# A change to a kernel

A Trainium2 kernel in raw Bass. Each change is traced through the code before it is run; then its result is given, and at the end why.

## The inputs

From the reference program:

~~~python
D_MODEL = 1024
BATCH = 1
SEQ = 512
DEPTH = 1
DEC_BATCH = 8
DEC_SEQ = 8
PAST_LEN = 2048
PAGE_SIZE = 128
A_GROUPS = ((128, 1), (512, 4), (2048, 16))
A_HEADS = 4
A_HEAD_DIM = 128
A_QKV = len(A_GROUPS) * A_HEADS * A_HEAD_DIM
A_OUT = A_HEADS * A_HEAD_DIM
Q_BLOCK = 128
R_HEADS = 4
R_KEY_DIM = 128
R_VAL_DIM = 256
R_QK = R_HEADS * R_KEY_DIM
R_V = R_HEADS * R_VAL_DIM
R_CHUNK = 128
ROPE_BASE = 10000.0
EPS = 1e-5
NEG_INF = -1e30
DEEPNORM_ALPHA = (2 * DEPTH) ** 0.25
DEEPNORM_BETA = (8 * DEPTH) ** -0.25
SPLIT_SIZES = (A_QKV, A_QKV, A_QKV, A_OUT, R_QK, R_QK, R_V, R_V, D_MODEL, D_MODEL)
D_IN = sum(SPLIT_SIZES)
SPLIT_POINTS = tuple(int(s) for s in np.cumsum(SPLIT_SIZES)[:-1])
kernel_name = 'dilated_retention_hybrid_step'
_drawn_inputs = setup_inputs
def setup_inputs(seed: int = 0) -> dict:
    key = jax.random.key(seed)
    ks = jax.random.split(key, 16)
    f32 = jnp.float32
    x_prompt = jax.random.normal(ks[0], (BATCH, SEQ, D_MODEL), f32)
    x_sample = jax.random.normal(ks[1], (DEC_BATCH, DEC_SEQ, D_MODEL), f32)
    caches = [jax.random.normal(ks[2 + g], (DEC_BATCH, min(w, PAST_LEN), 2, A_HEADS, A_HEAD_DIM), f32)
              for g, (w, _) in enumerate(A_GROUPS)]
    state_ret = 0.5 * jax.random.normal(ks[5], (DEC_BATCH, R_HEADS, R_KEY_DIM, R_VAL_DIM), f32)
    offs = np.concatenate([[0], np.cumsum(SPLIT_SIZES)])
    col_scale = np.ones((D_IN,), np.float32)
    col_scale[offs[2]:offs[3]] = DEEPNORM_BETA
    col_scale[offs[6]:offs[7]] = DEEPNORM_BETA
    w_in = jax.random.normal(ks[6], (D_MODEL, D_IN), f32) * (D_MODEL ** -0.5) * jnp.asarray(col_scale)
    w_pa = jax.random.normal(ks[7], (A_OUT, D_MODEL), f32) * (A_OUT ** -0.5) * DEEPNORM_BETA
    w_pb = jax.random.normal(ks[8], (R_V, D_MODEL), f32) * (R_V ** -0.5) * DEEPNORM_BETA
    w_o = jax.random.normal(ks[9], (D_MODEL, D_MODEL), f32) * (D_MODEL ** -0.5) * DEEPNORM_BETA
    gn_g = 1.0 + 0.02 * jax.random.normal(ks[10], (R_V,), f32)
    ln_g = 1.0 + 0.02 * jax.random.normal(ks[11], (D_MODEL,), f32)
    ln_b = 0.02 * jax.random.normal(ks[12], (D_MODEL,), f32)
    return {'x_prompt': x_prompt, 'x_sample': x_sample,
            'cache_kv_w128': caches[0], 'cache_kv_w512': caches[1], 'cache_kv_w2048': caches[2],
            'state_ret': state_ret,
            'w_in': w_in, 'w_pa': w_pa, 'w_pb': w_pb, 'w_o': w_o,
            'gn_g': gn_g, 'ln_g': ln_g, 'ln_b': ln_b}
def setup_inputs(seed=0):
    import zlib
    import numpy as np
    out = dict(_drawn_inputs(seed))
    spreads = {}
    factors = {}
    for name, (base, spread) in spreads.items():
        noise = np.random.default_rng([zlib.crc32(name.encode()), seed]).standard_normal(out[name].shape)
        drawn = base * np.exp(spread * noise) if base else spread * noise
        out[name] = jnp.asarray(drawn.astype(out[name].dtype))
    for name, factor in factors.items():
        out[name] = (out[name] * factor).astype(out[name].dtype)
    return out
~~~

## The kernel

This version passes the check below. Parts that the changes do not touch are left out, as marked.

~~~python
import math
from contextlib import ExitStack
import numpy as np
import concourse.bass as bass
from concourse import mybir
F32 = mybir.dt.float32
F32R = mybir.dt.float32r
ALU = mybir.AluOpType
ACT = mybir.ActivationFunctionType
AX = mybir.AxisListType
P = 128
D_MODEL, D_IN = 1024, 10240
KT_N = D_MODEL // P
SEQ, DEC_B, DEC_T = 512, 8, 8
NS = DEC_B * DEC_T
NTOK = NS + SEQ
QBLK = SEQ // P
TT = QBLK + 1
# ... lines 19 to 21 left out
G, H, DH = 3, 4, 128
RH, RK, RV = 4, 128, 256
A_QKV, A_OUT = G * H * DH, H * DH
OFF_Q, OFF_K, OFF_V = 0, A_QKV, 2 * A_QKV
OFF_ZA = 3 * A_QKV
# ... lines 27 to 32 left out
SCALE = DH ** -0.5
# ... lines 34 to 36 left out
MASKED = -1e32
CW = 256
# ... lines 39 to 42 left out
C0_C = C0_B + RH * B_CH
C0_O = C0_C + KT_N * C_CH
# ... lines 45 to 70 stand in the diff
PROB_GROUP = (4, 5, 6, 8)
_W = [("ident", P), ("slopes", 12), ("cos", TT * 64), ("sin", TT * 64), ("dmats", RH * NS), ("bias", COLS), ("kdec", RH * TT),
# ... lines 73 to 79 left out
def shape_constants():
    c = np.zeros((P, NCONST + RH * NHEAD), np.float32)
    per_head = c[:, NCONST:].reshape(P, RH, 2, P)
    def put(name, a):
        o, w = COL[name]
        c[0:a.shape[0], o:o + w] = np.asarray(a, np.float32).reshape(a.shape[0], w)
    put("ident", np.eye(P))
# ... lines 87 to 93 stand in the diff
        idx = (m, 4 * m + q % 4, 16 * m + q)
        for g, (w, d) in enumerate(GROUPS):
            dist = w + q - idx[g]
# ... lines 97 to 106 stand in the diff
    frac = np.arange(64, dtype=f32) * (f32(1) / f32(63))
    inv = (f32(1) / (10000.0 ** frac.astype(np.float64)).astype(f32)).astype(f32)
# ... lines 109 to 121 left out
    ds = j[None, :] - j[:, None]
# ... lines 123 to 145 left out
STATE_AT = (0, 4, 2, 6)
# ... lines 147 to 155 left out
        self.eng, self.sem, self.base, self.n, self.turn, self.per = eng, sem, 0, 0, None, 0
    def enter(self, turn, per):
        self.base, self.turn, self.per, self.n = self.base + self.n, turn, per, 0
    def leave(self, turns):
        assert self.n == self.per, f"links per turn: {self.n}, not {self.per}"
        self.base, self.turn, self.n = self.base + turns * self.per, None, 0
    def after(self, ins):
        ins.then_inc(self.sem, 1)
        self.n += 1
        v = self.base + self.n
        self.eng.wait_ge(self.sem, v if self.turn is None else self.turn * self.per + v)
def bass_hybrid_step(nc, x_prompt, x_sample, cache128, cache512, cache2048, state_ret, w_in, w_pa, w_pb, w_o,
                     gn_t, ln_g, ln_b, consts, dist_tab,
                     y_prompt, y_sample, kv128_p, kv512_p, kv2048_p, ret_p, kv128_s, kv512_s, kv2048_s, ret_s):
    caches = (cache128, cache512, cache2048)
    kv_p = (kv128_p, kv512_p, kv2048_p)
    kv_s = (kv128_s, kv512_s, kv2048_s)
    with ExitStack() as ctx:
        def sb(name, shape, dt=F32, scope=ctx):
            return scope.enter_context(nc.sbuf_tensor(name, shape, dt))
        def sem(name):
            return ctx.enter_context(nc.semaphore(name))
        bank = [ctx.enter_context(nc.psum_tensor(f"bank{b}", [P, 512], F32)) for b in range(8)]
# ... lines 179 to 190 left out
        def const(name, parts=P):
            o, w = COL[name]
            return con[0:parts, o:o + w]
# ... lines 194 to 198 left out
        qts = sb("qts", [P, H * G * NS], F32, scope_ab)
# ... lines 200 to 203 left out
        scope_a = ExitStack()
# ... lines 205 to 211 left out
        on = sb("on", [P, QBLK, DH], F32, scope_a)
        sg = sb("sg", [P, 2, HALF], F32, scope_a)
        nd = sb("nd", [P, sum(ND_W)], F32, scope_a)
        nmax = sb("nmax", [P, QBLK], F32, scope_a)
# ... lines 216 to 230 stand in the diff
        vr = sb("vr", [P, TT, RV], F32, scope_b)
# ... lines 232 to 234 left out
        krt = sb("krt", [P, SEQ], F32, scope_b)
        qdm = sb("qdm", [P, DEC_B * NS], F32, scope_b)
# ... lines 237 to 245 stand in the diff
        pm = sb("pm", [P, VTILES * TURNED], F32, scope_b)
        vown = sb("vown", [P, H * DH], F32, scope_b)
# ... lines 248 to 250 left out
        half = sb("half", [P, TT], F32, scope_b)
# ... lines 252 to 286 left out
        unit_free = sem("unit_free")
        gate_sig = sem("gate_sig")
        gate_free = sem("gate_free")
        tg_done = sem("tg_done")
# ... lines 291 to 296 left out
        o_read = sem("o_read")
# ... lines 298 to 302 left out
        a_end, b_end = sem("a_end"), sem("b_end")
        slot_in = [sem(f"slot_in{s}") for s in range(3)]
        key_in = sem("key_in")
        vown_in = sem("vown_in")
        far_in = sem("far_in")
        far_turned, far_row, far_prod, far_summed = sem("far_turned"), sem("far_row"), sem("far_prod"), sem("far_summed")
        far_out, far_free, far_back = sem("far_out"), sem("far_free"), sem("far_back")
        key_copied, key_used = sem("key_copied"), sem("key_used")
        v_used = [sem(f"v_used{s}") for s in range(3)]
# ... lines 312 to 331 left out
        y_stored, copied = sem("y_stored"), sem("copied")
# ... lines 333 to 338 left out
        def settle(eng):
            eng.sem_inc(passed, 1)
        @block.sync
        def _(sp):
# ... lines 343 to 347 left out
            def columns(c, offs, width, which=(0, 1)):
                for s in which:
                    dst = wraw[s].rearrange("p (k n) -> p k n", n=CW)
                    src = w_in.rearrange("(k p) n -> p k n", p=P)[:, 4 * s:4 * s + 4, :]
# ... lines 352 to 368 left out
            def rows(g, b, lo, n):
                w = GROUPS[g][0]
# ... lines 371 to 406 stand in the diff
            stage_a(0, False, True)
# ... lines 408 to 411 left out
            def head_constants(r):
# ... lines 413 to 421 stand in the diff
                    columns(c, (r * RK + OFF_QR, r * RK + OFF_KR), RK)
# ... lines 423 to 447 stand in the diff
                    w = GROUPS[g][0]
                    src = kv_s[g][bass.ds(r * 2 + x, 1), w - DEC_T:w, 1, :, :].rearrange("b t h d -> (b t) (h d)")
                    sp.dma_start(vown[g * DEC_T:(g + 1) * DEC_T, :], src).then_inc(vown_in, 16)
# ... lines 451 to 504 left out
            def out_chunk(c, n):
                src = w_o.rearrange("(k p) n -> p k n", p=P)
                for s in range(2):
                    dst = wraw[s][:, :].rearrange("p (k n) -> p k n", n=CW)
# ... lines 509 to 515 stand in the diff
                else:
# ... lines 517 to 523 left out
            for n in range(1, 4):
                out_chunk(C0_O + n, n)
                if n == 1:
                    sp.wait_ge(br_free, 4 + 4 * KT_N)
                    sp.dma_start(z[:, 0:QBLK, :], x_prompt[0].rearrange("(t p) d -> p t d", p=P)).then_inc(z_in, 16)
                    sp.dma_start(z[0:NS, QBLK, :], x_sample.rearrange("b t d -> (b t) d")).then_inc(z_in, 16)
# ... lines 530 to 536 stand in the diff
            tt = pool.tensor_tensor
# ... lines 538 to 542 left out
            def store_kv(h, which):
                done = k_stored if which == 0 else v_stored
                for g in range(G):
                    w = GROUPS[g][0]
                    o = (which * G + g) * DH
                    if which == 0 or g == 0:
                        lo = QBLK - 1 if g == 0 else 0
                        dst = kv_p[g][0].rearrange("(t p) c h d -> p t c h d", p=P)[:, :, which, bass.ds(h, 1), :]
                        pool.dma_start(dst.rearrange("p t h d -> p t (h d)"), kv[:, lo:QBLK, o:o + DH]).then_inc(done, 16)
                    else:
                        for a in range(2):
                            dst = kv_p[g][0].rearrange("(j p a) c h d -> p j a c h d", p=P, a=2)[:, :, a, which, bass.ds(h, 1), :]
                            pool.dma_start(dst.rearrange("p j h d -> p j (h d)"), kv[:, 2 * a:2 * a + 2, o:o + DH]).then_inc(done, 16)
                    dst = kv_s[g][:, w - DEC_T:w, which, bass.ds(h, 1), :].rearrange("b t h d -> b t (h d)")
                    src = ks[:, g * DH:(g + 1) * DH] if which == 0 else vn[:, g * DH:(g + 1) * DH]
                    pool.dma_start(dst, src).then_inc(done, 16)
# ... lines 559 to 571 stand in the diff
                pool.wait_ge(v_stored, h * 128 + 128)
# ... lines 573 to 587 stand in the diff
            x1, x2 = (qk[:, :, :].rearrange("p t (c e) -> p t c e", c=2)[:, :, :, 64 * n:64 * n + 64] for n in range(2))
# ... lines 589 to 592 left out
            def rotation(r):
                pool.wait_ge(unit_free, r * B_UNITS + (3 + U_B + 5))
# ... lines 595 to 649 left out
        def _(pe):
            def turn(out, in_):
                k = in_.shape[0]
                return pe.transpose(out, in_, ident[0:k, 0:k])
# ... lines 654 to 712 left out
            def attention_head(h, begun=0):
# ... lines 714 to 725 left out
                def scores(bi):
                    pe.wait_ge(score_free, h * QBLK + (bi + 1))
                    half, a = bi // 2, bi % 2
                    q = 2 * a * P + half * P
                    for g in range(G):
                        lo = half * P if g == 0 else 2 * a * P
# ... lines 732 to 735 left out
                def probs_by_key(bi, lo=0, hi=12):
# ... lines 737 to 739 left out
                    for x in range(lo, min(nb, hi)):
# ... lines 741 to 744 left out
                        if x % 4 == 3 or x == nb - 1:
                            last.then_inc(tg_done, 1)
# ... lines 747 to 753 stand in the diff
                        if x % 4 == 0:
# ... lines 755 to 766 left out
                def value_unit(u):
# ... lines 768 to 772 left out
                    lo = NS + t // 2 + 2 * P * (t % 2)
# ... lines 774 to 779 left out
                pe.wait_ge(unit_free, h * A_UNITS + (3 + 10))
                for g in range(2):
                    b = group_free(g)
                    for t in range(QBLK):
                        last = turn(b[:, t * P:(t + 1) * P], kv[:, t, g * DH:(g + 1) * DH])
# ... lines 785 to 790 stand in the diff
                last.then_inc(tg_done, 1)
# ... lines 792 to 795 left out
                last.then_inc(tg_done, 1)
                chunk_ready(h * A_CH + 3)
                for u in (14, 15, 16):
                    q2_za_unit(u)
# ... lines 800 to 806 stand in the diff
                scores(0)
# ... lines 808 to 845 left out
                pe.wait_ge(tg_free[b], TB_B + 1)
# ... lines 847 to 862 stand in the diff
            def retention_head(r, last_head):
                def value_unit(n):
# ... lines 865 to 887 stand in the diff
                            at = OWN_AT + g * DEC_T
                            last = pe.matmul(bank[4][quad(h), at:at + DEC_T], qm[:, o:o + DEC_T], kown[:, n:n + DEC_T],
                                             start=True, stop=True)
                    last.then_inc(cs_done, 1)
                def cached_probs(x):
                    pe.wait_ge(co_read, r * 2 + (x + 1))
# ... lines 894 to 900 stand in the diff
                def cached_output(x):
                    pe.wait_ge(cp_read, r * 2 + (x + 1))
                    settle(pe)
                    for i in range(VTILES):
                        if i == TILES:
                            pe.wait_ge(vown_in, r * (2 * 16 * G) + 16 * G * (x + 1))
                        for n, (lo, hi) in enumerate(SLOTS):
                            if i == lo:
                                pe.wait_ge(slot_in[n], r * 64 + (32 * x + 32))
# ... lines 910 to 1020 left out
# ... lines 1021 to 1028 stand in the diff
                output_group(0)
# ... lines 1030 to 1038 left out
                for e in range(2):
                    b = group(14 + e)
# ... lines 1041 to 1048 stand in the diff
                    settle(pe)
                    turn(b[:, 0:NS], ro[0:NS, QBLK, e * P:(e + 1) * P]).then_inc(rt_done, 1)
                if last_head:
                    first_gate(1, KT_N // 2)
            def sample_values(n, r):
# ... lines 1054 to 1061 stand in the diff
            for b in range(2):
                pe.wait_ge(rt_free[b], RH * 9 + 1)
            pe.wait_ge(co_read, 2 * RH + 1)
            pe.matmul(bank[7][:, 0:1], ident, ident[:, 0:1], start=True, stop=True).then_inc(b_end, 1)
            pe.wait_ge(b_end, 4)
            def feature_tile(f, begun=0):
# ... lines 1068 to 1072 left out
                for u in range(4):
# ... lines 1074 to 1077 left out
                    hi, lo, k0, n = (oah, oal, 0, H) if u < 2 else (ybh, ybl, H, 2 * RH)
# ... lines 1079 to 1100 left out
        def _(act):
# ... lines 1102 to 1120 left out
            def attention_head(h):
# ... lines 1122 to 1137 left out
                def next_high(j):
                    at = (-4, 0, 5, 10, 14, 18)[(j + 1) % 6]
                    more = 27 if j == 5 else 0
                    high(h * A_CH + (j + 1), (j + 1) % 2,
                         lambda: act.wait_ge(unit_done, h * A_UNITS + (UD + at + more)))
                next_high(0)
# ... lines 1144 to 1154 stand in the diff
                exponential(1)
# ... lines 1156 to 1169 left out
            def at(a, o, *dims):
                a = a[:, o:o + 1]
                return bass.AP(tensor=a.tensor, offset=a.offset, ap=[a.ap[0], *[list(d) for d in dims]])
            def queries(r, x):
                act.wait_ge(cs_done, r * 2 + (x + 1))
                settle(act)
                b = bass.ds(r * 2 + x, 1)
# ... lines 1177 to 1197 stand in the diff
                def rows(x):
                    act.wait_ge(rows_max, r * 2 + (x + 1))
                    act.activation(srow[:, :], srow[:, :], ACT.Exp, bias=smx[:, 0:1], accum_out=smx[:, 1:2])\
                        .then_inc(rows_exp, 1)
                def cached_output(x):
                    act.wait_ge(v_done, r * 2 + (x + 2))
                    act.activation(srow[:, 0:P], bank[4][:, 0:DH], ACT.Copy).then_inc(co_copied, 1)
# ... lines 1205 to 1211 stand in the diff
                act.activation(qrt[:, :], bank[7][:, :], ACT.Copy).then_inc(qrt_done, 1)
# ... lines 1213 to 1219 stand in the diff
                if not last:
                    queries(r + 1, 0)
                    high(r * B_CH + (C0_B + 3), 1, used_b(10))
                cached_output(1)
# ... lines 1224 to 1236 stand in the diff
            act.sem_inc(b_end, 1)
            act.wait_ge(b_end, 4)
            act.activation(oah[:, :, :].rearrange("p k n -> p (k n)"), oa[:, :], ACT.Copy).then_inc(split_h, 1)
            for e in range(2):
                act.activation(ybh[:, RH * e:RH * (e + 1), :].rearrange("p k n -> p (k n)"),
                               yb[:, e * RH * NTOK:(e + 1) * RH * NTOK], ACT.Copy).then_inc(split_h, 1)
# ... lines 1243 to 1268 left out
        def _(dve):
# ... lines 1270 to 1289 left out
            def attention_head(h):
                def unit(u):
                    dve.wait_ge(unit_done, h * A_UNITS + (UD + u + 1))
                    return bank[unit_bank(u)]
                def group(n):
                    dve.wait_ge(tg_done, h * A_TG + (TD + n + 1))
                    return bank[6 + n % 2]
                def queries(u, g, s):
# ... lines 1298 to 1306 stand in the diff
                    if s == 0:
                        dve.tensor_scalar(q[:, 0:j, :], b[:, NS:HALF].rearrange("p (j a) -> p j a", a=2), SCALE, None,
                                          ALU.mult).then_inc(unit_free, 1)
                    else:
                        dve.tensor_scalar(q[:, j:2 * P, :], b[:, 0:HALF].rearrange("p (j a) -> p j a", a=2), SCALE, None,
                                          ALU.mult).then_inc(unit_free, 1)
# ... lines 1313 to 1335 left out
                def softmax(bi):
# ... lines 1337 to 1342 left out
                    for g in range(G):
                        n = BLOCKS[bi][g] * P
                        table = bi % 2 if g == 0 else g + 1
                        end = ND_O[table] + ND_W[table]
# ... lines 1347 to 1360 left out
                def output(bi):
                    dve.wait_ge(exp_done, h * QBLK + (bi + 1))
                    own.after(dve.reciprocal(rinv[:, bi:bi + 1], rsum[:, bi:bi + 1]))
# ... lines 1364 to 1369 stand in the diff
                    for t in range(TT):
# ... lines 1371 to 1385 stand in the diff
                def za(n):
                    silu(16 + n, n, oa[:, bass.ds(h * NTOK + n * HALF, HALF)])
                def zr(n):
# ... lines 1389 to 1432 stand in the diff
                    o = oa[:, bass.ds(h * NTOK + (NS + 2 * n * P), 2 * P)].rearrange("p (j a) -> p j a", a=2)
                    tt(o, b[:, 0:2 * P].rearrange("p (a j) -> p j a", a=2), o, ALU.mult).then_inc(tg_free[n % 2], 1)
# ... lines 1435 to 1458 left out
            def retention_head(r, last):
# ... lines 1460 to 1462 left out
                def at(a, o, *dims):
                    a = a[:, o:o + 1]
                    return bass.AP(tensor=a.tensor, offset=a.offset, ap=[a.ap[0], *[list(d) for d in dims]])
                def rows(x):
                    dve.wait_ge(cs_done, r * 2 + (x + 2))
                    settle(dve)
                    tt(srow[:, 0:FAR_AT], bank[4][:, 0:FAR_AT], const("bias")[:, 0:FAR_AT], ALU.add)
# ... lines 1470 to 1476 stand in the diff
                    settle(dve)
# ... lines 1478 to 1482 left out
                    dve.tensor_copy(at(pm[0:OWN, :], TILES * TURNED, (DEC_T, H), (1, DEC_T)),
                                    at(bank[5][0:OWN, :], 3 * P, (QUAD, H), (1, DEC_T))).then_inc(cp_read, 1)
# ... lines 1485 to 1717 left out
~~~

## The check

Each version is built for the chip and then run in the instruction-level simulator with its race detector on. The run must end, and the outputs must be finite and agree with the reference within bounds. A version can fail by a data race, a semaphore race, a deadlock, NaN or inf, wrong values, a read of memory that it has not written, or a refusal by the build. The simulator fills memory that was never written with NaN and refuses most reads of bytes that still belong to an earlier tile.

## Change 1, to the kernel above

~~~diff
--- before.py
+++ after.py
@@ -45,26 +45,23 @@
 ZR_UNIT = 23
 A_UNITS = 27
 B_UNITS = 10
-A_TG, B_TG = 12, 10
+A_TG, B_TG = 12, 2
 U_B = H * A_UNITS
 TG_B = TD + H * A_TG
 TB_B = H * A_TG // 2
 A_COPY_B = 5
-D_COPY_B = A_COPY_B - 2
 QUAD = P // H
 TURNED = H * DEC_T
-KTILES, TILES = 5, 13
-KEYT = 3
+TILES = 13
 VTILES = TILES + 1
 OWN = G * DEC_T
-OWN_AT, FAR_AT = 2 * P, 2 * P + OWN
-COLS = FAR_AT + P
-Q_VARIANTS = G + 4
+OWN_AT, FAR_AT = P, P + OWN
+COLS = FAR_AT + 2 * P
 SLOTS = ((0, 5), (5, 9), (9, 13))
-KEY_BANK = (2, 3, 0, 2, 3)
-FAR_Q = DEC_T // 2
+FAR_M = 32
 FAR_PIECE = 8
-FAR_PIECES = 64 // FAR_PIECE
+FAR_PIECES = 2 * 64 // FAR_PIECE
+FAR_IN = 16 * (4 + 2 * DEC_T)
 ND_W = (384, 384, 256, 256)
 ND_O = (0, 384, 768, 1024)
 BLOCKS = ((2, 1, 1), (2, 1, 1), (3, 2, 2), (3, 2, 2))
@@ -87,7 +84,7 @@
     slope = 2.0 ** (-8.0 * np.arange(1, G * H + 1) / (G * H)).reshape(G, H)
     put("slopes", np.broadcast_to(slope.T.reshape(1, G * H), (P, G * H)))
     bias = np.zeros((H, QUAD, COLS))
-    near, own, far = bias[:, :DEC_T, 0:OWN_AT].reshape(H, DEC_T, 2, P), np.zeros((H, DEC_T, G, DEC_T)), bias[:, :DEC_T, FAR_AT:]
+    old, own = np.zeros((H, DEC_T, G, P)), np.zeros((H, DEC_T, G, DEC_T))
     m = np.arange(P)
     t = np.arange(DEC_T)
     for q in range(DEC_T):
@@ -97,10 +94,10 @@
             new = q - t
             ok = (new >= 0) & (new % d == 0)
             for h in range(H):
-                to = far[h, q] if g == 2 else near[h, q, g]
-                to[:] = np.where(dist <= w, -slope[g, h] * dist, MASKED)
+                old[h, q, g] = np.where(dist <= w, -slope[g, h] * dist, MASKED)
                 own[h, q, g] = np.where(ok, -slope[g, h] * new, MASKED)
-    bias[:, :DEC_T, 0:OWN_AT] = near.reshape(H, DEC_T, OWN_AT)
+    bias[:, :DEC_T, 0:OWN_AT] = old[:, :, 0]
+    bias[:, :DEC_T, FAR_AT:] = old[:, :, 1:].reshape(H, DEC_T, 2 * P)
     bias[:, :DEC_T, OWN_AT:FAR_AT] = own.reshape(H, DEC_T, OWN)
     put("bias", bias.reshape(P, COLS))
     f32 = np.float32
@@ -216,15 +213,15 @@
         rsum = sb("rsum", [P, QBLK], F32, scope_a)
         rinv = sb("rinv", [P, QBLK], F32, scope_a)
         far = sb("far", [P, 64, DH], F32, scope_a)
-        qdup = sb("qdup", [P, P], F32, scope_a)
-        qrow = sb("qrow", [P, DH], F32, scope_a)
-        fsum = sb("fsum", [P, 64], F32, scope_a)
-        fscr = nc.dram_tensor("fscr", (H, DEC_T, 2 * DEC_B, 64), F32, kind="Internal").ap()
+        qdup = sb("qdup", [P, 3, P], F32, scope_a)
+        qrow = sb("qrow", [P, 3, DH], F32, scope_a)
+        fsum = sb("fsum", [P, 2, 64], F32, scope_a)
+        fscr = nc.dram_tensor("fscr", (2, H, DEC_T, P * DEC_B), F32, kind="Internal").ap()
         scope_a.close()
         scope_b = ExitStack()
         cslot = [sb(f"cslot{s}", [P, n, H * DH], F32, scope_b) for s, n in enumerate((5, 4, 4))]
-        keyslot = sb("keyslot", [P, KTILES, H * DH], F32, scope_b)
-        keyt = [sb(f"keyt{j}", [P, H * P], F32, scope_b) for j in range(KEYT)]
+        keyslot = sb("keyslot", [P, H * DH], F32, scope_b)
+        keyt = sb("keyt", [P, H * P], F32, scope_b)
         qk = sb("qk", [P, TT, 2 * RK], F32, scope_b)
         rot = sb("rot", [P, TT, 2 * RK], F32, scope_b)
         kd = sb("kd", [P, TT, RK], F32, scope_b)
@@ -237,9 +234,9 @@
         atts = sb("atts", [NS, NS], F32, scope_b)
         st = sb("st", [P, DEC_B, RV], F32, scope_b)
         schain = sb("schain", [P, QBLK, RV], F32, scope_b)
-        fars = sb("fars", [P, 2 * P], F32, scope_b)
+        fars = sb("fars", [P, 2, 2 * P], F32, scope_b)
         km = sb("km", [NS, DEC_B * RK], F32, scope_b)
-        qm = sb("qm", [P, Q_VARIANTS * TURNED], F32, scope_b)
+        qm = sb("qm", [P, G * TURNED], F32, scope_b)
         kown = sb("kown", [P, G * H * DEC_T], F32, scope_b)
         srow = sb("srow", [P, COLS], F32, scope_b)
         smx = sb("smx", [P, 4], F32, scope_b)
@@ -371,36 +368,41 @@
                 src = caches[g][b].rearrange("s c h d -> s (c h d)")[DEC_T:w]
                 dst = kv_s[g][b].rearrange("s c h d -> s (c h d)")[0:w - DEC_T]
                 sp.dma_start(dst[bass.ds(lo, n), :], src[bass.ds(lo, n), :]).then_inc(copied, 16)
+            def middle_keys(h):
+                sp.wait_ge(far_summed, h * FAR_PIECES + FAR_PIECES)
+                settle(sp)
+                src = caches[1].rearrange("b (n m j) c h e -> j (b n) m c (h e)", n=4, j=4)
+                for j in range(4):
+                    sp.dma_start(far[j:P:4, 0:FAR_M, :], src[j, :, :, 0, bass.ds(h * DH, DH)]).then_inc(far_in, 16)
             def far_keys(h, half):
-                if half == 0:
-                    sp.wait_ge(far_summed, h * FAR_PIECES + FAR_PIECES)
-                    settle(sp)
+                sp.wait_ge(far_summed, h * FAR_PIECES + (FAR_PIECES + (8 if half == 0 else 4)))
+                settle(sp)
                 src = caches[2].rearrange("b (n m q) c h e -> q (b n) m c (h e)", q=16, n=2)
-                for q in range(half * FAR_Q, (half + 1) * FAR_Q):
-                    sp.dma_start(far[q:P:DEC_T, :, :], src[q, :, :, 0, bass.ds(h * DH, DH)])\
-                        .then_inc(far_in, 16)
+                m = slice(half * FAR_M, (half + 1) * FAR_M)
+                for q in range(DEC_T):
+                    sp.dma_start(far[q:P:DEC_T, m, :], src[q, :, m, 0, bass.ds(h * DH, DH)]).then_inc(far_in, 16)
             def stage_a(h, last, first=False):
-                cols = [(OFF_K + 1024, OFF_V), (OFF_Q, OFF_Q + 512), (OFF_Q + 1024, OFF_ZA), (OFF_V + 512, OFF_V + 1024)]
+                cols = [(OFF_K + 1024, OFF_V), (OFF_Q + 512, OFF_Q), (OFF_Q + 1024, OFF_ZA), (OFF_V + 512, OFF_V + 1024)]
                 for j, (a, b) in enumerate(cols):
                     columns(h * A_CH + (j + 1), (h * DH + a, h * DH + b), DH)
                     if j == 0 and first:
                         sp.dma_start(con[:, P:NCONST], consts[:, P:NCONST]).then_inc(con_in, 16)
                     elif j == 0:
                         rows(2, 0, h * 510, 510)
-                    elif j < 3:
-                        far_keys(h, j - 1)
-                    else:
+                    elif j == 1:
+                        middle_keys(h)
+                    elif j == 2:
                         rows(2, 1, h * 510, 510)
                 columns(h * A_CH + 5, (h * RV + OFF_ZR,), CW)
-                rows(2, 2, h * 510, 510)
+                far_keys(h, 1)
                 if first:
                     rows(2, 0, 0, 510)
+                far_keys(h, 0)
                 if last:
                     columns(C0_B, (OFF_QR, OFF_KR), RK)
                 else:
                     columns(h * A_CH + 6, (h * DH + (DH + OFF_K), h * DH + (DH + OFF_K + 512)), DH)
-                for b in range(D_COPY_B, A_COPY_B - 1):
-                    rows(2, b, h * 510, 510)
+                rows(2, 2, h * 510, 510)
                 for b in range(A_COPY_B - 1):
                     rows(1, b, h * 126, 126)
                     rows(0, b, h * 30, 30)
@@ -413,9 +415,9 @@
                 sp.dma_start(hcon[:, :], consts[:, bass.ds(NCONST + r * NHEAD, NHEAD)]).then_inc(hcon_in, 16)
             head_constants(0)
             def far_scores(r):
-                src = fscr.rearrange("h q x m -> h q (x m)")
+                src = fscr.rearrange("g h q x -> h q g x")
                 for h in range(H):
-                    sp.dma_start(fars[h * QUAD:h * QUAD + DEC_T, :], src[h, :, bass.ds(r * (2 * P), 2 * P)])\
+                    sp.dma_start(fars[h * QUAD:h * QUAD + DEC_T, :, :], src[h, :, :, bass.ds(r * (2 * P), 2 * P)])\
                         .then_inc(far_back, 16)
             def retention_chunk(c, r, which):
                 if which == 0:
@@ -423,25 +425,25 @@
                 else:
                     columns(c, (r * RV + OFF_VR,), CW)
             views = [caches[g].rearrange("b (m d) c h e -> b m d c (h e)", d=GROUPS[g][1]) for g in range(G)]
-            def load_tiles(b, which, slot):
+            def load_values(b, slot):
                 def pick(g, lo, k):
-                    return views[g][bass.ds(b, 1), :, lo:lo + k, which, :].rearrange("b m d e -> m (b d) e")
+                    return views[g][bass.ds(b, 1), :, lo:lo + k, 1, :].rearrange("b m d e -> m (b d) e")
                 if slot == 0:
-                    dst, landed = (keyslot, key_in) if which == 0 else (cslot[slot], slot_in[slot])
-                    sp.dma_start(dst[:, 0:1, :], pick(0, 0, 1)).then_inc(landed, 16)
-                    sp.dma_start(dst[:, 1:5, :], pick(1, 0, 4)).then_inc(landed, 16)
+                    sp.dma_start(cslot[slot][:, 0:1, :], pick(0, 0, 1)).then_inc(slot_in[slot], 16)
+                    sp.dma_start(cslot[slot][:, 1:5, :], pick(1, 0, 4)).then_inc(slot_in[slot], 16)
                 else:
                     sp.dma_start(cslot[slot][:, 0:4, :], pick(2, SLOTS[slot][0] - 5, 4)).then_inc(slot_in[slot], 32)
             def keys(r, x):
-                sp.wait_ge(tg_done, r * B_TG + (TG_B + KTILES * x))
-                load_tiles(r * 2 + x, 0, 0)
+                sp.wait_ge(tg_done, r * B_TG + (TG_B + x))
+                src = views[0][bass.ds(r * 2 + x, 1), :, 0:1, 0, :].rearrange("b m d e -> m (b d) e")
+                sp.dma_start(keyslot[:, :].rearrange("p (a e) -> p a e", a=1), src).then_inc(key_in, 16)
             def near_values(r, x):
                 sp.wait_ge(v_used[0], r * 2 + (x + 1))
-                load_tiles(r * 2 + x, 1, 0)
+                load_values(r * 2 + x, 0)
             def far_values(r, x):
                 for slot in (1, 2):
                     sp.wait_ge(v_used[slot], r * 2 + (x + 1))
-                    load_tiles(r * 2 + x, 1, slot)
+                    load_values(r * 2 + x, slot)
             def own_values(r, x):
                 sp.wait_ge(v_done, r * 2 + (x + 1))
                 for g in range(G):
@@ -509,7 +511,7 @@
                     load_half(c, s, [(dst, src[:, 4 * s:4 * s + 4, n * CW:(n + 1) * CW])])
             def stage_c(f, last):
                 branch_chunk(f * C_CH + (C0_C + 1), f)
-                for b in range(A_COPY_B, DEC_B):
+                for b in (A_COPY_B - 2, *range(A_COPY_B, DEC_B)):
                     rows(2, b, f * 255, 255)
                 if last:
                     out_chunk(C0_O, 0)
@@ -530,7 +532,7 @@
                     for dst, src in ((lng, ln_g), (lnb, ln_b)):
                         sp.dma_start(dst[:, :], src.rearrange("(a d) -> a d", a=1).to_broadcast([P, D_MODEL]))\
                             .then_inc(ln_in, 16)
-            sp.wait_ge(copied, 16 * (H * 3 * (A_COPY_B - 1) + RH * 4 + KT_N * 3 * (DEC_B - A_COPY_B)))
+            sp.wait_ge(copied, 16 * (H * (3 * A_COPY_B - 4) + RH * 4 + KT_N * (3 * (DEC_B - A_COPY_B) + 1)))
         @block.gpsimd
         def _(pool):
             own = Links(pool, pool_l)
@@ -559,13 +561,18 @@
             with pool.Fori(0, H) as h:
                 pool.wait_ge(unit_free, h * A_UNITS + (3 + 10))
                 store_kv(h, 0)
-                pool.wait_ge(far_row, h + 1)
-                for m in range(0, 64, FAR_PIECE):
-                    if m == 0:
-                        pool.wait_ge(far_in, h * 128 + 128)
-                    a = far[:, m:m + FAR_PIECE, :]
-                    tt(a, a, qrow[:, :].rearrange("p (a e) -> p a e", a=1).to_broadcast([P, FAR_PIECE, DH]),
-                       ALU.mult).then_inc(far_prod, 1)
+                def products(n, to, of):
+                    for m in range(0, FAR_M, FAR_PIECE):
+                        tt(far[:, to + m:to + m + FAR_PIECE, :], far[:, of + m:of + m + FAR_PIECE, :],
+                           qrow[:, n:n + 1, :].to_broadcast([P, FAR_PIECE, DH]), ALU.mult).then_inc(far_prod, 1)
+                pool.wait_ge(far_row, h * 2 + 1)
+                pool.wait_ge(far_in, h * FAR_IN + 16 * 4)
+                products(0, FAR_M, 0)
+                products(1, 0, 0)
+                pool.wait_ge(far_row, h * 2 + 2)
+                for side in (1, 0):
+                    pool.wait_ge(far_in, h * FAR_IN + 16 * (4 + DEC_T * (2 - side)))
+                    products(2, side * FAR_M, side * FAR_M)
                 pool.wait_ge(unit_free, h * A_UNITS + (3 + 23))
                 store_kv(h, 1)
                 pool.wait_ge(k_stored, h * 96 + 96)
@@ -573,15 +580,19 @@
                 pool.sem_inc(kv_out, 1)
                 pool.wait_ge(far_summed, h * FAR_PIECES + 2 * FAR_PIECES)
                 settle(pool)
-                pool.dma_start(fscr[bass.ds(h, 1)].rearrange("h q x m -> x q (h m)"), fsum[:, :]).then_inc(far_out, 16)
-                pool.wait_ge(far_out, h * 16 + 16)
+                for e in range(2):
+                    dst = fscr[0, bass.ds(h, 1), 4 * e:4 * e + 4, :].rearrange("h j (x m) -> x j (h m)", m=FAR_M)
+                    pool.dma_start(dst, fsum[:, 0, e * FAR_M:(e + 1) * FAR_M]).then_inc(far_out, 16)
+                dst = fscr[1, bass.ds(h, 1)].rearrange("h q (x m) -> x q (h m)", m=64)
+                pool.dma_start(dst, fsum[:, 1, :]).then_inc(far_out, 16)
+                pool.wait_ge(far_out, h * 48 + 48)
                 pool.sem_inc(far_free, 1)
             pool.sem_inc(a_end, 1)
             pool.wait_ge(a_end, 4)
             own.after(pool.memset(qk[NS:P, QBLK, :], 0.0))
             own.after(pool.memset(half[:, :], -0.5))
             own.after(pool.memset(vown[:, :], 0.0))
-            own.after(pool.memset(fars[:, :], 0.0))
+            own.after(pool.memset(fars[:, :, :], 0.0))
             pool.memset(qdm[:, :], 0.0).then_inc(kd_done, 1)
             pool.wait_ge(kd_done, 1)
             pool.wait_ge(con_in, 16)
@@ -747,7 +758,7 @@
                 def output(bi):
                     pe.wait_ge(o_read, h * QBLK + (bi + 1))
                     if bi == 0:
-                        pe.wait_ge(far_row, h + 1)
+                        pe.wait_ge(far_row, h * 2 + 2)
                         settle(pe)
                     blocks = key_blocks(bi)
                     for x, (g, k) in enumerate(blocks):
@@ -785,6 +796,12 @@
                     last.then_inc(tg_done, 1)
                 for u in (11, 12, 13):
                     query_unit(u)
+                    if u == 11:
+                        pe.wait_ge(unit_free, h * A_UNITS + (3 + 11))
+                        pe.wait_ge(o_read, h * QBLK + 1)
+                        for e in range(2):
+                            last = turn(bank[2][:, (2 + e) * P:(3 + e) * P], qdup[:, e, :])
+                        last.then_inc(far_turned, 1)
                 b = group_free(2)
                 for t in range(QBLK):
                     last = turn(b[:, t * P:(t + 1) * P], kv[:, t, 2 * DH:3 * DH])
@@ -800,7 +817,7 @@
                     if u == 15:
                         pe.wait_ge(unit_free, h * A_UNITS + (3 + 15))
                         pe.wait_ge(o_read, h * QBLK + 1)
-                        turn(bank[2][:, P:2 * P], qdup[:, :]).then_inc(far_turned, 1)
+                        turn(bank[2][:, P:2 * P], qdup[:, 2, :]).then_inc(far_turned, 1)
                 group_read(2)
                 group_read(3)
                 pe.wait_ge(unit_free, h * A_UNITS + (3 + 16))
@@ -847,16 +864,11 @@
             pe.matmul(bank[7][:, 0:1], ident, ident[:, 0:1], start=True, stop=True).then_inc(a_end, 1)
             for u in range(1, TT):
                 qk_unit(0, 0, u)
-            def transpose_tile(r, x, j):
-                if j == 0:
-                    pe.wait_ge(key_in, r * 64 + (32 * x + 32))
-                    settle(pe)
-                if j == 2:
-                    pe.wait_ge(unit_free, r * B_UNITS + (3 + U_B + 5 + 4 * x))
-                if j > 2:
-                    pe.wait_ge(key_copied, r * (2 * KTILES) + (KTILES * x + j - 2))
+            def turn_keys(r, x):
+                pe.wait_ge(key_in, r * 32 + (16 * x + 16))
+                settle(pe)
                 for h in range(H):
-                    last = turn(bank[KEY_BANK[j]][:, h * P:(h + 1) * P], keyslot[:, j, h * DH:(h + 1) * DH])
+                    last = turn(bank[2][:, h * P:(h + 1) * P], keyslot[:, h * DH:(h + 1) * DH])
                 last.then_inc(tg_done, 1)
             def quad(h):
                 return slice(h * QUAD, h * QUAD + DEC_T)
@@ -865,23 +877,13 @@
                     t = (QBLK, 0, 1, 2, 3)[n]
                     natural(1, r * B_UNITS + (U_B + 5 + n + 2), t, (5 + n) % 2)
                 def cached_scores(x):
-                    def score_tile(j):
-                        pe.wait_ge(key_copied, r * (2 * KTILES) + (KTILES * x + j + 1))
-                        g, variant = (0, 0) if j == 0 else (1, G + j - 1)
-                        for h in range(H):
-                            o = variant * TURNED + h * DEC_T
-                            last = pe.matmul(bank[4][quad(h), g * P:(g + 1) * P], qm[:, o:o + DEC_T],
-                                             keyt[j % KEYT][:, h * P:(h + 1) * P], start=(j < 2), stop=(j in (0, KTILES - 1)))
-                        last.then_inc(key_used, 1)
-                    for j in range(2, 4):
-                        transpose_tile(r, x, j)
+                    pe.wait_ge(key_copied, r * 2 + (x + 1))
                     pe.wait_ge(qm_done, r * 2 + (x + 1))
                     settle(pe)
-                    score_tile(0)
-                    score_tile(1)
-                    transpose_tile(r, x, 4)
-                    for j in range(2, KTILES):
-                        score_tile(j)
+                    for h in range(H):
+                        last = pe.matmul(bank[4][quad(h), 0:P], qm[:, h * DEC_T:(h + 1) * DEC_T],
+                                         keyt[:, h * P:(h + 1) * P], start=True, stop=True)
+                    last.then_inc(key_used, 1)
                     for g in range(G):
                         for h in range(H):
                             o, n = g * TURNED + h * DEC_T, (g * H + h) * DEC_T
@@ -894,7 +896,7 @@
                     settle(pe)
                     pe.wait_ge(rows_norm, r * 2 + (x + 1))
                     settle(pe)
-                    for n, o in enumerate((0, P, FAR_AT)):
+                    for n, o in enumerate((0, FAR_AT, FAR_AT + P)):
                         turn(bank[5][:, n * P:(n + 1) * P], srow[:, o:o + P])
                     pe.matmul(bank[5][0:QUAD, 3 * P:4 * P], srow[:, OWN_AT:OWN_AT + QUAD], ident, start=True, stop=True)\
                         .then_inc(cp_done, 1)
@@ -1021,8 +1023,7 @@
                 cached_output(0)
                 att_group()
                 cached_turn(0)
-                transpose_tile(r, 1, 0)
-                transpose_tile(r, 1, 1)
+                turn_keys(r, 1)
                 state_group(0)
                 state_group(1)
                 cached_scores(1)
@@ -1041,8 +1042,7 @@
                     blocks(lambda t, c: turn(b[:, c], ro[:, t, e * P:(e + 1) * P]))
                 cached_turn(1)
                 if not last_head:
-                    transpose_tile(r + 1, 0, 0)
-                    transpose_tile(r + 1, 0, 1)
+                    turn_keys(r + 1, 0)
                     sample_values(B_UNITS, r)
                 for e in range(2):
                     b = group(16 + e)
@@ -1054,8 +1054,7 @@
                 chunk_ready(r * B_CH + (n // B_UNITS * B_CH + C0_B + 1))
                 natural(1, r * B_UNITS + (n + U_B + 5 + 2), QBLK, 1)
             sample_values(0, 0)
-            transpose_tile(0, 0, 0)
-            transpose_tile(0, 0, 1)
+            turn_keys(0, 0)
             with pe.Fori(0, RH - 1) as r:
                 retention_head(r, False)
             retention_head(RH - 1, True)
@@ -1144,11 +1143,14 @@
                 next_high(1)
                 group(0, kt[:, 0, :], bank[6][:, :])
                 next_high(2)
+                act.wait_ge(far_summed, h * FAR_PIECES + FAR_PIECES)
+                act.wait_ge(far_turned, h * 2 + 1)
+                act.activation(qrow[:, 0:2, :], bank[2][:, 2 * P:].rearrange("p (n e) -> p n e", e=DH), ACT.Copy)\
+                    .then_inc(far_row, 1)
                 group(2, kt[:, 2, :].rearrange("p (a j) -> p j a", a=2), bank[6][:, :].rearrange("p (j a) -> p j a", a=2))
                 next_high(3)
-                act.wait_ge(far_summed, h * FAR_PIECES + FAR_PIECES)
-                act.wait_ge(far_turned, h + 1)
-                act.activation(qrow[:, :], bank[2][:, P:2 * P], ACT.Copy).then_inc(far_row, 1)
+                act.wait_ge(far_turned, h * 2 + 2)
+                act.activation(qrow[:, 2, :], bank[2][:, P:2 * P], ACT.Copy).then_inc(far_row, 1)
                 sigmoid(16, 0)
                 sigmoid(17, 1)
                 exponential(0)
@@ -1177,21 +1179,14 @@
                 q = qts[:, :].rearrange("p (h g b q) -> p g h b q", g=G, b=DEC_B, q=DEC_T)
                 act.activation(at(qm, 0, (TURNED, G), (DEC_T, H), (1, DEC_T)), q[:, :, :, b, :].rearrange("p g h b q -> p g h (b q)"),
                                ACT.Copy)
-                q = qts[:, :].rearrange("p (h g b e j) -> p g j h b e", g=G, b=DEC_B, e=2, j=4)
-                act.activation(at(qm, G * TURNED, (TURNED + 1, 4), (DEC_T, H), (4, 2)),
-                               q[:, 1, :, :, b, :].rearrange("p j h b e -> p j h (b e)"), ACT.Copy)
                 k = ktn[:, :].rearrange("p (h g b t) -> p g h b t", g=G, b=DEC_B, t=DEC_T)
                 act.activation(kown[:, :].rearrange("p (g h t) -> p g h t", g=G, h=H),
                                k[:, :, :, b, :].rearrange("p g h b t -> p g h (b t)"), ACT.Copy).then_inc(qm_done, 1)
-            def key_tiles(r, x, first, end):
-                for j in range(first, end):
-                    if j == 0:
-                        act.wait_ge(key_used, r * (2 * KTILES) + (KTILES * x + 1))
-                        settle(act)
-                    if j >= KEYT:
-                        act.wait_ge(key_used, r * (2 * KTILES) + (KTILES * x + 1 + j - KEYT + 1))
-                    act.wait_ge(tg_done, r * B_TG + (TG_B + KTILES * x + j + 1))
-                    act.activation(keyt[j % KEYT][:, :], bank[KEY_BANK[j]][:, :], ACT.Copy).then_inc(key_copied, 1)
+            def key_copy(r, x):
+                act.wait_ge(key_used, r * 2 + (x + 1))
+                settle(act)
+                act.wait_ge(tg_done, r * B_TG + (TG_B + x + 1))
+                act.activation(keyt[:, :], bank[2][:, :], ACT.Copy).then_inc(key_copied, 1)
             def retention_head(r, last):
                 def used_b(n):
                     return lambda: act.wait_ge(unit_done, r * B_UNITS + (UD + U_B + n))
@@ -1205,7 +1200,6 @@
                 def group(n, out, in_):
                     act.wait_ge(rt_done, r * 18 + (n + 1))
                     act.activation(out, in_, ACT.Copy).then_inc(rt_free[n % 2], 1)
-                key_tiles(r, 0, 2, KTILES)
                 rows(0)
                 queries(r, 1)
                 act.wait_ge(rt_done, r * 18 + 2)
@@ -1213,7 +1207,7 @@
                 group(3, krt[:, :], bank[7][:, :])
                 high(C0_C if last else r * B_CH + (C0_B + 2), 0, used_b(5))
                 cached_output(0)
-                key_tiles(r, 1, 0, KTILES)
+                key_copy(r, 1)
                 rows(1)
                 group(12, ro[:, 0:2, :], bank[6][:, :].rearrange("p (t e) -> p t e", e=RV))
                 group(13, ro[:, 2:4, :], bank[7][:, :].rearrange("p (t e) -> p t e", e=RV))
@@ -1224,13 +1218,13 @@
                 if last:
                     high(C0_C + 1, 1, used_b(10), 6 * P)
                 else:
-                    key_tiles(r, 2, 0, 2)
+                    key_copy(r, 2)
             act.wait_ge(a_end, 4)
             act.wait_ge(kd_done, 1)
             high(C0_B + 1, 1, lambda: act.wait_ge(unit_done, UD + U_B))
             act.wait_ge(cleared, 1)
             queries(0, 0)
-            key_tiles(0, 0, 0, 2)
+            key_copy(0, 0)
             with act.Fori(0, RH - 1) as r:
                 retention_head(r, False)
             retention_head(RH - 1, True)
@@ -1298,9 +1292,14 @@
                     b = unit(u)
                     if s == 0:
                         dve.tensor_scalar(qts[:, bass.ds(h * (G * NS) + g * NS, NS)], b[:, 0:NS], SCALE, None, ALU.mult)
+                        if g == 1:
+                            for e in range(2):
+                                q = b[:, 0:NS].rearrange("p (b a e j) -> p b a e j", a=1, e=2, j=4)[:, :, :, e, :]
+                                dve.tensor_scalar(qdup[:, e, :].rearrange("p (b n j) -> p b n j", n=4, j=4),
+                                                  q.to_broadcast([P, DEC_B, 4, 4]), SCALE, None, ALU.mult)
                         if g == 2:
                             for n in range(2):
-                                dve.tensor_scalar(qdup[:, :].rearrange("p (b n q) -> p b n q", q=DEC_T, n=2)[:, :, n, :],
+                                dve.tensor_scalar(qdup[:, 2, :].rearrange("p (b n q) -> p b n q", q=DEC_T, n=2)[:, :, n, :],
                                                   b[:, 0:NS].rearrange("p (b q) -> p b q", q=DEC_T), SCALE, None, ALU.mult)
                     q = qt[:, g, :].rearrange("p (a j) -> p j a", a=2)
                     j = (HALF - NS) // 2
@@ -1364,6 +1363,15 @@
                     dve.wait_ge(o_done, h * QBLK + (bi + 1))
                     dve.tensor_scalar(on[:, bi, :], bank[2][:, 0:P], rinv[:, bi:bi + 1], None, ALU.mult)\
                         .then_inc(o_read, 1)
+                def far_sum(n):
+                    dve.wait_ge(far_prod, h * FAR_PIECES + (n + 1))
+                    if n == 0:
+                        dve.wait_ge(far_free, h + 1)
+                        settle(dve)
+                    m = (n // 4 % 2 ^ 1) * FAR_M + n % 4 * FAR_PIECE
+                    o = (m + FAR_M) % (2 * FAR_M) if n < 8 else m
+                    dve.tensor_reduce(fsum[:, n // 8, o:o + FAR_PIECE], far[:, m:m + FAR_PIECE, :], AX.X, ALU.add)\
+                        .then_inc(far_summed, 1)
                 c = h * A_CH
                 dve.wait_ge(kv_out, h + 1)
                 for j in range(2):
@@ -1371,15 +1379,17 @@
                         if t == 2:
                             low(c + (j + 1), (j + 1) % 2)
                         keys_values(5 * j + t, t, CW * j)
-                queries(10, 0, 0)
+                queries(10, 1, 0)
                 b = group(1)
                 dve.tensor_copy(kt[:, 1, :].rearrange("p (a j) -> p j a", a=2), b[:, :].rearrange("p (j a) -> p j a", a=2))\
                     .then_inc(tg_free[1], 1)
                 low(c + 3, 1)
                 for u in range(1, 4):
-                    queries(10 + u, u // 2, u % 2)
+                    queries(10 + u, 1 - u // 2, u % 2)
                 b = group(3)
                 dve.tensor_copy(ktn[:, bass.ds(h * (G * NS), G * NS)], b[:, 0:G * NS]).then_inc(tg_free[1], 1)
+                far_sum(0)
+                far_sum(1)
                 queries(14, 2, 0)
                 low(c + 4, 0)
                 queries(15, 2, 1)
@@ -1389,44 +1399,43 @@
                     silu(23 + n, 2 + n, yb[:, bass.ds(h * (2 * NTOK) + n * HALF, HALF)])
                 def values(u):
                     keys_values(u, u - 18, 2 * CW)
-                def far_sum(n):
-                    dve.wait_ge(far_prod, h * FAR_PIECES + (n + 1))
-                    if n == 0:
-                        dve.wait_ge(far_free, h + 1)
-                        settle(dve)
-                    dve.tensor_reduce(fsum[:, n * FAR_PIECE:(n + 1) * FAR_PIECE],
-                                      far[:, n * FAR_PIECE:(n + 1) * FAR_PIECE, :], AX.X, ALU.add).then_inc(far_summed, 1)
+                far_sum(2)
+                far_sum(3)
                 za(0)
                 softmax(0)
+                far_sum(4)
                 za(1)
                 softmax(1)
+                far_sum(5)
                 values(18)
-                far_sum(0)
+                far_sum(6)
                 values(19)
+                far_sum(7)
                 low(c + 5, 1)
-                far_sum(1)
+                far_sum(8)
                 values(20)
                 softmax(2)
                 values(21)
                 probs(1, 5)
                 values(22)
-                far_sum(2)
+                far_sum(9)
                 softmax(3)
                 output(0)
                 zr(0)
                 probs(2, 7)
                 output(1)
-                far_sum(3)
+                far_sum(10)
+                far_sum(11)
                 low(c + 6, 0)
                 zr(1)
                 probs(3, 9)
                 output(2)
-                far_sum(4)
-                far_sum(5)
+                far_sum(12)
+                far_sum(13)
                 zr(2)
                 output(3)
-                far_sum(6)
-                far_sum(7)
+                far_sum(14)
+                far_sum(15)
                 zr(3)
                 for n in range(2):
                     b = group(10 + n)
@@ -1470,7 +1479,8 @@
                     if x == 0:
                         dve.wait_ge(far_back, r * (16 * H) + 16 * H)
                         settle(dve)
-                    own.after(tt(srow[:, FAR_AT:COLS], fars[:, x * P:(x + 1) * P], const("bias")[:, FAR_AT:COLS], ALU.add))
+                    old = [a.rearrange("p (g m) -> p g m", g=2) for a in (srow[:, FAR_AT:COLS], const("bias")[:, FAR_AT:COLS])]
+                    own.after(tt(old[0], fars[:, :, x * P:(x + 1) * P], old[1], ALU.add))
                     dve.tensor_reduce(smx[:, 0:1], srow[:, :], AX.X, ALU.max, negate=True).then_inc(rows_max, 1)
                 def probs(x):
                     dve.wait_ge(cp_done, r * 2 + (x + 1))
~~~

### Trace

1. Hunks in order.
- Constants: `B_TG` 10 to 2, `OWN_AT` 2P to P, `FAR_PIECES` 8 to 16, `FAR_IN` = 16*(4+16) = 320.
- Bias table: group 0 first, then own, then groups 1 and 2.
- Buffers: `qdup`, `qrow`, `fsum`, `fscr`, `fars` grow; `keyslot`, `keyt`, `qm` shrink.
- SP: new `middle_keys`, split `far_keys`, swapped query columns, moved `rows`, one-tile `keys`.
- Pool: 16 products per head, three stores of `fsum`.
- PE: `qdup` turns into bank 2 after units 11 and 15; `turn_keys` replaces `transpose_tile`.
- ACT: two `qrow` copies, `key_copy`.
- DVE: `queries` order, `qdup` writes, 16 `far_sum` calls, `fars` add.

2. Do bias and score columns agree? `COLS` was 280+128 = 408 and is 152+256 = 408. The near matmul fills bank 4 columns 0:128, own fills 128:152, and `srow[:, 0:FAR_AT]` takes 0:152. The far add fills 152:408 as two groups of 128, matching `old[:, :, 1:]`. The turns at `(0, FAR_AT, FAR_AT + P)` keep group order for `pm`.

3. Middle layout: partition b*16+n*4+j, row m. `qdup[:, e, :]` puts query 4e+j at column b*16+n*4+j. For n = 0..3 `far_sum` reads rows m = 32..63 (query half 0) and writes o = 0..31; for n = 4..7 it reads 0..31 (half 1) and writes 32..63. The stores take `fsum[:, 0, e*32:(e+1)*32]` to queries 4e..4e+3 at x*32+m, which is b*128+n*32+m. `fars` then reads r*256+x*128, sequence 2r+x. The values agree.

4. Operand forms: the broadcast query is [P, 8, 4, 4], three free dims, with one PSUM input on DVE. Pool multiplies only SBUF operands. These are legal.

5. Does the query swap break unit numbering? `cols[1]` is now (Q+512, Q), and `queries(10, 1, 0)`, then u = 11 (g 1, s 1), 12 (g 0, s 0), 13 (g 0, s 1) match it. The body of `query_unit` is left out.

6. Can PE's second `qdup` turn into bank 2 meet ACT's read of bank 2 columns 2P:4P? PE waits `unit_free` 3+15, so DVE has passed `queries(14, 2, 0)`. Ahead of that DVE ran `far_sum(0)`, which waits `far_prod`; Pool's products wait `far_row, h * 2 + 1`, raised by that ACT copy. The chain orders the turn after the read, so the bank hazard the Trainium skill's PSUM page warns of is closed.

7. Is `qrow` overwritten early? ACT waits `far_summed, h * FAR_PIECES + FAR_PIECES`, so all sums of the head before, hence all its products, are done. The initial credit on `far_summed` is in left-out lines; the old wait at h = 0 already had that form.

8. Deadlock? SP at `far_keys(h, 1)` has issued chunks 1 to 5 and needs sums 0..3. DVE reaches `far_sum(3)` after `queries(15, 2, 1)` and the lines around it, with chunks up to 4. `far_keys(h, 0)` needs sums 0..7, all before `low(c + 5, 1)`; chunk 5 was issued earlier. `far_sum(8)` needs only side 1, already issued. `low(c + 6, 0)` follows `far_sum(11)`, and chunk 6 is issued after sum 7. `middle_keys(h + 1)` needs sum 15, after chunk 6. On ACT `next_high(3)` comes before the wait for `far_turned` 2, and DVE needs that chunk only after unit 14. No cycle in the printed lines.

9. Are rows of `far` overwritten early? Side 1 (rows 32..63) is loaded after sums 0..3, which read exactly those rows. Side 0 is loaded after sums 4..7, which read rows 0..31. Product 0 reads rows 0..31 and product 1, later on the same partitions and queue, overwrites them with no wait between. Buffer reuse by the loads is ordered.

10. Does each Pool wait on `far_in` prove its own data landed? Head 0: the middle load is four DMAs, 64. The first wait is 64. `far_keys(0, 1)` cannot start before sums exist, and these need that wait, so 64 is exact.
The second wait, `16 * (4 + DEC_T * (2 - side))` with side 1, is 192. Side 1's eight DMAs raise 64 to 192, side 0's eight raise 192 to 320, on one semaphore.
Does anything hold side 0 until side 1 has landed? SP issues side 1, then `rows(2, 0, 0, 510)` for the first head, then waits only `far_summed` = FAR_PIECES + 8. Those eight sums concern the middle keys: `products(0, ...)` and `products(1, ...)`, gated by `far_in` 64. Pool's wait for 192 comes after both, and none of the eight sums depends on it.

11. So both sides may be in flight together. With 112 increments from side 1 and 16 from side 0 the count is also 192. Both ride SP, but the Trainium skill's DMA page says completion is not FIFO per issuing engine, and that two DMAs in flight on one semaphore can satisfy a wait before the earlier one has fully landed. Each engine's own increments are ordered, yet one engine may run ahead of another. Then `products(2, 32, 32)` may read rows 32..63 while a side 1 transfer is still writing them. Heads 1 to 3 repeat it at h*320+192. The final wait, 320, is a full total and is sound. The 192 wait can be met by different increments: a semaphore race, with a possible data race behind it.

12. Keys in the later stage: `keys` waits TG_B + 2r + x, so the previous turn has finished reading `keyslot`; the `key_in` target is 32r+16x+16, one DMA per step, the next issued only after the turn. `key_copy` waits `key_used` 2r+x+1 before writing `keyt`; `cached_scores` waits `key_copied`. The place of `cached_scores(0)` is in left-out lines.

13. Copy totals: three `rows(2)` plus eight others make 11 = 3*5-4 per head; sequence 3 moves to the last stage, 8*255 = 4*510 rows, hence the +1. `far_out` is 48 for three stores. Stage A's buffers grow 1024+1024+256 = 2304 bytes; the total cannot be formed.

14. Weighing: layout, bank 2, slot reuse and blocking order hold. The one fault is the partial wait on `far_in` at 192, with side 0's DMAs unordered against it. Side 1 would normally land long before eight more sums are done, so values would likely be right on most schedules; an ordering check on semaphores need not depend on that timing. The forecast is a semaphore race, with doubt only over whether same-queue DMAs are treated there as ordered.

Verdict before the run: it fails with a semaphore race (chance of passing: 30 in 100).

### Result

The version failed with a semaphore race.

~~~text
SemaphoreRace: SP (I-124) increments semaphore 143:far_in from 192 to 208 and is not ordered after Pool (I-1250)'s wait for it >= 192, which can be met by SP (I-113) (incremented it to 80), SP (I-114) (incremented it to 96), SP (I-115) (incremented it to 112), SP (I-116) (incremented it to 128), SP (I-117) (incremented it to 144), SP (I-118) (incremented it to 160), SP (I-119) (incremented it to 176), SP (I-120) (incremented it to 192) and also by SP (I-114) (incremented it to 96), SP (I-115) (incremented it to 112), SP (I-116) (incremented it to 128), SP (I-117) (incremented it to 144), SP (I-118) (incremented it to 160), SP (I-119) (incremented it to 176), SP (I-120) (incremented it to 192) and this update: on hardware the wait may pass after either.
~~~

## Trying a fix

Step 11 found this fault: Pool I-1250 is the wait for `far_in` >= 192, SP I-113 to I-120 are side 1's transfers, and SP I-124, from 192 to 208, belongs to side 0. Side 0 must be issued only after SP sees side 1's full count.

~~~diff
--- before.py
+++ after.py
@@ -377,4 +377,6 @@
             def far_keys(h, half):
                 sp.wait_ge(far_summed, h * FAR_PIECES + (FAR_PIECES + (8 if half == 0 else 4)))
+                if half == 0:
+                    sp.wait_ge(far_in, h * FAR_IN + 16 * (4 + DEC_T))
                 settle(sp)
                 src = caches[2].rearrange("b (n m q) c h e -> q (b n) m c (h e)", q=16, n=2)
~~~

SP's new wait takes `h * 320 + 192`, exactly the middle and side 1 transfers, so every side 0 increment follows the increments that Pool counts. The wait needs only transfers already issued, so it closes no deadlock cycle, and it adds no buffer or semaphore. The remaining risk is a fault that the early stop hid, in the later heads, the `fscr` round trip or the new key path, parts of which rest on left-out lines. Chance of passing: 77 in 100.

The patched version passed the check.

The pass confirms that side 0's increments now follow the ones Pool's wait counts; the patched version was not run on a chip. It cures the fault with more order than needed: SP issues neither side 0 nor anything behind it until side 1 has landed, so the two sides no longer overlap in flight. "Side 0 must be issued only after SP sees side 1's full count" is too strong: a semaphore per side would also do.

## Why change 1 failed

A wait that different increments can meet is a semaphore race, unless the uncounted increment is ordered after the wait or after the increments it counted. Before the change Pool waited once per head, for `h * 128 + 128`, the full total of both halves. A chip could be harmed: the Trainium skill's DMA page reports stale data when in-flight DMAs share a semaphore, and here `products(2, 32, 32)` could read rows not yet landed (not run).

The trace in hindsight. The forecast was right, and steps 10 and 11 decided it. One aside is false: step 14 says side 1 lands "long before eight more sums are done"; side 1 is issued after sums 0 to 3 and side 0 after sum 7, so four more sums lie between. The result settles step 14's doubt: the checker does not treat these SP DMAs as ordered in completion. Step 7 rested on an unseen initial credit, step 5 on the left-out body of `query_unit`, and step 12 on the unseen place of `cached_scores(0)`; the patched version's pass showed no fault there.

To carry over. When a change splits one full-total DMA wait into partial waits on the same semaphore, check that the later group's DMAs cannot be issued until the earlier wait has passed or the earlier group has fully landed; otherwise keep the wait for the full total, or give the later group its own semaphore.
